# A change to a kernel

A Trainium2 kernel in Tile for eight cores. Each change is traced through the code before it is run; then its result is given, and at the end why.

## The inputs

From the reference program:

~~~python
D_MODEL = 1024
BATCH = 1
SEQ = 512
DEPTH = 1
CONV_DIM = 512
CONV_WIDTH = 31
GLA_HEADS = 4
GLA_DK = 128
GLA_DV = 256
GLA_LOWRANK = 16
GLA_TAU = 16.0
GLA_CHUNK = 64
QK_DIM = GLA_HEADS * GLA_DK
V_DIM = GLA_HEADS * GLA_DV
N_BRANCH = 2
N_GROUPS = 4
EXPERTS_PER_GROUP = 8
N_EXPERTS = N_GROUPS * EXPERTS_PER_GROUP
TOP_K = 2
D_EXPERT = 512
EPS = 1e-6
N_MOD = 6
IN_SIZES = (2 * CONV_DIM, QK_DIM, QK_DIM, V_DIM, V_DIM, GLA_LOWRANK, N_BRANCH * D_MODEL)
IN_DIM = 2 * CONV_DIM + 2 * QK_DIM + 2 * V_DIM + GLA_LOWRANK + N_BRANCH * D_MODEL
kernel_name = "hybrid_conv_gla_hmoe_adaln_block"
_drawn_inputs = setup_float32
def setup_float32(seed: int = 0) -> dict:
    key = jax.random.key(0)
    ks = jax.random.split(key, 32)
    f32 = jnp.float32
    L, D = DEPTH, D_MODEL
    def nrm(k, shape, scale):
        return jax.random.normal(k, shape, f32) * scale
    def gain(k, shape):
        return 1.0 + 0.05 * jax.random.normal(k, shape, f32)
    return {
        "x": jax.random.normal(ks[0], (BATCH, SEQ, D), f32),
        "c": jax.random.normal(ks[1], (BATCH, D), f32),
        "w_ada": nrm(ks[2], (L, D, N_MOD * D), 0.5 * D ** -0.5),
        "b_ada": nrm(ks[3], (L, N_MOD * D), 0.02),
        "g_norm1": gain(ks[4], (L, D)),
        "w_in": nrm(ks[5], (L, D, IN_DIM), D ** -0.5),
        "w_dw": nrm(ks[6], (L, CONV_WIDTH, 1, CONV_DIM), CONV_WIDTH ** -0.5),
        "b_dw": nrm(ks[7], (L, CONV_DIM), 0.02),
        "g_conv_ln": gain(ks[8], (L, CONV_DIM)),
        "b_conv_ln": nrm(ks[9], (L, CONV_DIM), 0.02),
        "w_conv_pw": nrm(ks[10], (L, CONV_DIM, D), CONV_DIM ** -0.5),
        "b_conv_pw": nrm(ks[11], (L, D), 0.02),
        "w_a2": nrm(ks[12], (L, GLA_LOWRANK, QK_DIM), GLA_LOWRANK ** -0.5),
        "b_a2": nrm(ks[13], (L, QK_DIM), 0.02),
        "g_gla_norm": gain(ks[14], (L, V_DIM)),
        "w_gla_o": nrm(ks[15], (L, V_DIM, D), V_DIM ** -0.5),
        "w_out": nrm(ks[16], (L, D, D), D ** -0.5),
        "g_norm2": gain(ks[17], (L, D)),
        "w_router_g": nrm(ks[18], (L, D, N_GROUPS), D ** -0.5),
        "b_router_g": nrm(ks[19], (L, N_GROUPS), 0.01),
        "w_router_e": nrm(ks[20], (L, D, N_EXPERTS), D ** -0.5),
        "b_router_e": nrm(ks[21], (L, N_EXPERTS), 0.01),
        "w1": nrm(ks[22], (L, N_EXPERTS, D, D_EXPERT), D ** -0.5),
        "w3": nrm(ks[23], (L, N_EXPERTS, D, D_EXPERT), D ** -0.5),
        "w2": nrm(ks[24], (L, N_EXPERTS, D_EXPERT, D), D_EXPERT ** -0.5),
        "w_ada_f": nrm(ks[25], (D, 2 * D), 0.5 * D ** -0.5),
        "b_ada_f": nrm(ks[26], (2 * D,), 0.02),
        "g_final": gain(ks[27], (D,)),
    }
def setup_float32(seed=0):
    import zlib
    import numpy as np
    out = dict(_drawn_inputs(seed))
    spreads = {}
    factors = {'b_ada': 3.148,
     'g_norm1': 4.174,
     'b_dw': 8.0,
     'g_conv_ln': 6.823,
     'b_conv_ln': 23.778,
     'b_conv_pw': 23.677,
     'b_a2': 8.0,
     'g_gla_norm': 7.477,
     'g_norm2': 3.353,
     'b_router_g': 8.0,
     'b_router_e': 31.064}
    for name, (base, spread) in spreads.items():
        noise = np.random.default_rng([zlib.crc32(name.encode()), seed]).standard_normal(out[name].shape)
        drawn = base * np.exp(spread * noise) if base else spread * noise
        out[name] = __import__('jax').numpy.asarray(drawn.astype(out[name].dtype))
    for name, factor in factors.items():
        out[name] = (out[name] * factor).astype(out[name].dtype)
    return out
def setup_inputs():
    return {k: jnp.asarray(v).astype(jnp.bfloat16) for k, v in setup_float32(0).items()}
~~~

## The kernel

This version passes the check below. Parts that the changes do not touch are left out, as marked.

~~~python
import numpy as np
import concourse.bass as bass
import concourse.tile as tile
from concourse import mybir
from concourse.replica_groups import CoreAddress, get_dma_mask_from_physical, logical_to_physical_core_id
F32, F16, BF = mybir.dt.float32, mybir.dt.float16, mybir.dt.bfloat16
AF = mybir.ActivationFunctionType
OP = mybir.AluOpType
G8 = [list(range(8))]
ALL = ("core_a", "core_b", "hbm")
D, S, CAP = 1024, 512, 64
EPS = 1e-6
def input_shard_spec():
    return {
        "c": (None, ALL),
        "w_ada": (None, ALL, None),
        "w_ada_f": (ALL, None),
        "w_dw": (None, None, None, ALL),
        "b_dw": (None, ALL),
        "g_conv_ln": (None, ALL),
        "b_conv_ln": (None, ALL),
        "w_conv_pw": (None, None, ALL),
# ... lines 23 to 31 left out
def _pack(cols, dt):
    off, parts, o = {}, [], 0
    for k, v in cols.items():
        off[k] = (o, v.shape[1])
        o += v.shape[1]
        parts.append(v)
    return np.concatenate(parts, 1).astype(dt), off
def _consts():
# ... lines 40 to 47 left out
    selv = np.zeros((128, 12))
    selv[np.arange(12), np.arange(12)] = 1
# ... lines 50 to 52 left out
    a = {
# ... lines 54 to 63 left out
        "pos": np.tile((np.arange(64)[:, None] < np.arange(64)[None, :]) * 1.0, (2, 2)),
        "iota": np.tile(np.arange(1, CAP + 1)[None, :], (128, 1)),
# ... lines 66 to 71 left out
class Pin:
    def __init__(self, eng, tc):
        self._e, self._tc = eng, tc
    def __getattr__(self, n):
        f = getattr(self._e, n)
        def g(*a, **k):
            r = f(*a, **k)
            if hasattr(r, "ins"):
                self._tc.keep_in_program_order(r)
            return r
        return g
def kernel(tc: tile.TileContext, ins: dict, outs: list) -> None:
    nc = tc.nc
    V, A, T, P, SP = (Pin(e, tc) for e in (nc.vector, nc.scalar, nc.tensor, nc.gpsimd, nc.sync))
# ... lines 86 to 90 left out
    pid = nc.sync.partition_id()
    head = pid // 2
# ... lines 93 to 98 left out
    ):
        def t(shape, dt, name, tag=None, bufs=1):
            return sb.tile(shape, dt, name=name, tag=tag or name, bufs=bufs)
        def tmp(name, p=128, dt=F32):
            return sb.tile([p, 512], dt, name=name, tag="tmp", bufs=8)
        def ps(shape, dt=F32, name="p"):
            return pp.tile(shape, dt, name=name, tag="ps", bufs=8)
        loads = []
        def after(load, what):
            tc.add_manual_dep(load.ins, what.ins.name, mybir.DependencyInfo(mybir.DependencyClass.Sync, mybir.DependencyReason.DATA), reason="order of exchanges and loads")
        def ld(out_, in_, window=4):
            r_ = SP.dma_start(out=out_, in_=in_)
            if window and len(loads) >= window:
                tc.add_manual_dep(r_.ins, loads[-window].ins.name, mybir.DependencyInfo(mybir.DependencyClass.Sync, mybir.DependencyReason.DATA), reason="paced")
            if window:
                loads.append(r_)
            return r_
# ... lines 116 to 124 left out
        fr = [u2a[:, 4 * i:4 * i + 4].rearrange("p a (b f) -> p (a b) f", b=2).bitcast(BF) for i in range(2)]
        mTr = t([128, 8, 64], F16, "mTr")
# ... lines 127 to 131 left out
        kA = {k: cA[:, o:o + n] for k, (o, n) in oA.items()}
        kB = {k: cB[:, o:o + n] for k, (o, n) in oB.items()}
        ident, ones = kA["ident"], kA["ones"]
# ... lines 135 to 137 left out
        b16 = t([20, 512], BF, "b16")
        vt = t([32, 128], BF, "vt")
        wa1p = t([128, 8, 32], BF, "wa1p")
        wa2f = t([128, 128], BF, "wa2f")
        eps = t([128, 1], F32, "eps")
        dm = t([1, 1], F32, "dm")
        def table(func):
            A.activation(out=dm[:], in_=eps[0:1], func=func)
# ... lines 146 to 152 left out
        w_in = ins["w_in"]
        def win(c0, n):
            return w_in[0, :, bass.ds(c0, n)].rearrange("(k p) f -> p k f", p=128)
        wqk = t([128, 8, 256], BF, "wqk", tag="w2_1")
        wv = t([128, 8, 256], BF, "wv", tag="w3_1")
        wcr = t([128, 2, 8, 128], BF, "wcr")
        wcg, wr_ = wcr[:, 0], wcr[:, 1]
# ... lines 160 to 169 left out
        P.dma_start(out=vt[8:9, :], in_=ins["g_gla_norm"][:, :])
        P.dma_start(out=vt[9:10, :], in_=ins["b_conv_pw"][:, :])
        for n_, k_ in enumerate(("b_dw", "g_conv_ln", "b_conv_ln")):
            P.dma_start(out=vt[10 + n_:11 + n_, :].rearrange("o (t f) -> o t f", t=2), in_=ins[k_].unsqueeze(1).to_broadcast([1, 2, 64]) if hasattr(ins[k_], "unsqueeze") else ins[k_][:, :].unsqueeze(1).to_broadcast([1, 2, 64]))
        P.dma_start(out=vt[16:32, 0:64], in_=ins["w_dw"][0, 0:31:2, 0, :])
        P.dma_start(out=vt[17:32, 64:128], in_=ins["w_dw"][0, 1:31:2, 0, :])
        cc_cm = tc.collective(replica_groups=G8, shared_outs=[x_[:] for x_ in shared], sems=16)
        cc = cc_cm.__enter__()
        sems = iter(cc.sems)
        def gather(dst, src, pat):
            s = next(sems)
            inc = cc.remote_dma_broadcast_einops(dst, src, remote_sem=s, repeat=pat)
            cc.wait_inc(s, inc, acquire=[dst])
        def a2a(dst, src, pat):
            s = next(sems)
            inc = cc.remote_dma_broadcast_einops(dst, src, remote_sem=s, rearrange=pat)
            cc.wait_inc(s, inc, acquire=[dst])
        wz = ps([128, 512], name="wz")
        def warm(n):
            for _ in range(n):
                T.matmul(wz[:], lhsT=ident, rhs=cA[:, 0:512], start=True, stop=True)
        warm(6)
        th = t([128, 1], F32, "cth")
        A.activation(out=th[:], in_=csb[:], func=AF.Tanh, scale=0.5)
        ch = t([128, 1], F32, "chalf")
        V.tensor_scalar(out=ch[:], in0=csb[:], scalar1=0.5, scalar2=None, op0=OP.mult)
        ca = t([128, 1], F32, "ca")
        V.scalar_tensor_tensor(out=ca[:], in0=th[:], scalar=1.0, in1=ch[:], op0=OP.add, op1=OP.mult)
        ca32 = t([128, 32], F16, "ca32")
        V.tensor_copy(out=ca32[:], in_=ca[:].to_broadcast([128, 32]))
        ARS = AF.Abs_reciprocal_sqrt
        def mod_partial(wt, dst, eng=None):
            pm = ps([128, 512], name="pm")
            for j in range(4):
                last = T.matmul(pm[32 * j:32 * j + 32, :], lhsT=ca32[:], rhs=wt[:, 512 * j:512 * j + 512], start=True, stop=True, tile_position=(0, 32 * j))
            if eng is V:
                V.tensor_copy(out=dst, in_=pm[:])
            else:
                A.copy(out=dst, in_=pm[:])
            return last
# ... lines 210 to 217 left out
        def norm(i):
            V.tensor_scalar(out=xn[:, i], in0=x_sb[:, i], scalar1=rsx[:, i:i + 1], scalar2=None, op0=OP.mult)
# ... lines 220 to 224 left out
        gather(modr[:], msrc[0:128:32, :], "R p f -> S (R p) f")
        ld(wa1p[:, :, 0:16], win(4096, 16), 0)
        first = ld(wqk[:, :, 0:128], win(head * 128 + 1024, 128), 0)
        after(first, gate)
        for j in range(4):
            ld(wa2f[32 * j:32 * j + 16, :], ins["w_a2"][0], 0)
        ld(wa2f[16:17, :], ins["b_a2"][:, :], 0)
        ld(wcg[:, :, 0:64], win(pid * 64, 64))
        ld(wcg[:, :, 64:128], win(pid * 64 + 512, 64))
        ld(wqk[:, :, 128:256], win(head * 128 + 1536, 128))
        ld(cB[:], cBd[:], 0)
        ld(wr_, win(pid * 128 + 3072, 128))
        ld(wv[:, :, 0:128], win(pid * 128 + 2048, 128))
        ld(wv[:, :, 128:256], win(oth * 128 + 2048, 128))
        sq_v(1)
        norm(0)
# ... lines 241 to 243 left out
        A.activation(out=xn[:, 1], in_=x_sb[:, 1], func=AF.Copy, scale=rsx[:, 1:2])
# ... lines 245 to 249 left out
        def transposes(i):
            for k in range(8):
                T.transpose(xT[k // 2][:, k % 2, 128 * i:128 * i + 128], xn[:, i, 128 * k:128 * k + 128], ident)
# ... lines 253 to 256 left out
        A.copy(out=vT[:], in_=pvt[:])
# ... lines 258 to 272 left out
        V.scalar_tensor_tensor(out=A1[:].rearrange("p (j i) -> p j i", j=2), in0=pv[:, 2:4, :], scalar=1.0, in1=g1s.rearrange("p (j i) -> p j i", j=2), op0=OP.add, op1=OP.mult)
        V.tensor_copy(out=sh1[:].rearrange("p (j i) -> p j i", j=2), in_=pv[:, 0:2, :])
# ... lines 275 to 281 left out
        V.tensor_scalar(out=lgh[:, 0:2], in0=vT[:, 11:13], scalar1=0.5, scalar2=None, op0=OP.mult)
        V.tensor_scalar(out=lgh[:, 2:3], in0=vT[:, 11:12], scalar1=-0.5, scalar2=None, op0=OP.mult)
        V.tensor_scalar(out=gh[:], in0=ggl, scalar1=0.5, scalar2=None, op0=OP.mult)
        msr = t([128, 3, 512], F32, "msr", tag="w2_0")
        V.memset(msr[0:1, 0, 0:1], 0.0)
        ld(wgt[:, :, 0:128], win(pid * 128 + 4112, 128))
        ld(wgt[:, :, 128:256], win(pid * 128 + 5136, 128))
        wpw = t([128, 8, 128], BF, "wpw")
        wgo = t([128, 8, 128], BF, "wgo")
        xo = t([128, 512], BF, "xo")
        wr = t([128, 8, 36], BF, "wr")
        brr = t([1, 36], BF, "brr")
        wa2x = t([128, 4096], BF, "wa2x", tag="w2_3")
        waf = t([128, 2048], BF, "waf", tag="w3_2")
        wo = [t([128, 4, 1024], BF, f"wo{i}", tag=["w2_2", "w3_3"][i]) for i in range(2)]
        w1t = [t([128, 8, 512], BF, f"w1_{e}") for e in range(2)]
        w3t = [t([128, 8, 512], BF, "w3_0"), None]
        w2t = [None] * 4
        def ld1(tile_, w, e):
            src = ins[w][0, e].rearrange("(k p) f -> p k f", p=128)
            k_, f_ = src.shape[1:]
            for j in range(k_):
                for c in range(0, f_, 512):
                    ld(tile_[:, j, c:c + 512], src[:, j, c:c + 512], 7)
        for j in range(4):
            ld(wa2x[:, 1024 * j:1024 * j + 1024], ins["w_ada"][0, :, 2048 + 1024 * j:3072 + 1024 * j])
        for j in range(2):
            ld(waf[:, 1024 * j:1024 * j + 1024], ins["w_ada_f"][:, 1024 * j:1024 * j + 1024])
        ld(b16[12:16, :], ins["b_ada_f"].rearrange("(k f) -> k f", f=512), 0)
        ld(b16[16:18, :], ins["g_norm2"].rearrange("o (k f) -> (o k) f", f=512), 0)
        ld(b16[18:20, :], ins["g_final"].rearrange("(k f) -> k f", f=512), 0)
        for th_ in range(2):
            ld(wpw[64 * th_:64 * th_ + 64], ins["w_conv_pw"][0].rearrange("(r p) f -> p r f", p=64))
        ld(wgo[:], ins["w_gla_o"][0].rearrange("(r p) f -> p r f", p=128))
        for i in range(2):
            for j in range(4):
                for c in range(0, 1024, 512):
                    ld(wo[i][:, j, c:c + 512], ins["w_out"][0, 512 * i + 128 * j:512 * i + 128 * j + 128, c:c + 512], 7)
        for hf in range(2):
            ld(xo[64 * hf:64 * hf + 64, :], ins["x"][0, bass.ds(pid * 64, 64), 512 * hf:512 * hf + 512], 0)
        ld(wr[:, :, 0:4], ins["w_router_g"][0].rearrange("(k p) f -> p k f", p=128), 0)
        ld(wr[:, :, 4:36], ins["w_router_e"][0].rearrange("(k p) f -> p k f", p=128), 0)
        ld(brr[:, 0:4], ins["b_router_g"][:, :], 0)
        ld(brr[:, 4:36], ins["b_router_e"][:, :], 0)
        ld1(w1t[0], "w1", 0)
        ld1(w3t[0], "w3", 0)
        ld1(w1t[1], "w1", 1)
# ... lines 329 to 346 left out
        expert_loads = loads[-96:]
        def projT(w, c0, name, order=range(8), mid=None):
            p_ = ps([128, 512], name=name)
            for n_, k in enumerate(order):
                T.matmul(p_[:], lhsT=w[:, k, c0:c0 + 128], rhs=uT[:, k], start=(n_ == 0), stop=(n_ == 7))
                if n_ == 3 and mid is not None:
                    mid()
            return p_
# ... lines 355 to 361 left out
        A.activation(out=a1[:], in_=pa[:], func=AF.Identity, bias=kA["e16"])
        pg = ps([128, 4, 128], name="pg")
        ls = t([128, 4, 128], F16, "ls")
        def decay_logits():
            for i in range(4):
                T.matmul(pg[:, i], lhsT=a1[:, 128 * i:128 * i + 128], rhs=wa2f[:], start=True, stop=True)
        pc = projT(wcg, 0, "pc", mid=decay_logits)
        A.activation(out=ls[:], in_=pg[:], func=AF.Softplus, scale=-1.0)
        table(AF.Exp)
        sg = tmp("sg", 64)
        A.activation(out=sg[:], in_=pc[64:128, :], func=AF.Tanh, scale=0.5)
        V.scalar_tensor_tensor(out=zp[0:64, 30:542], in0=sg[:], scalar=1.0, in1=pc[0:64, :], op0=OP.add, op1=OP.mult)
        dg = t([128, 16, 64], F16, "dg")
        P.tensor_tensor(out=dg[:], in0=kA["dident"].unsqueeze(1).to_broadcast([128, 16, 64]), in1=vT[:, 16:32].unsqueeze(2).to_broadcast([128, 16, 64]), op=OP.mult)
        P.tensor_copy(out=zp[64:128, 31:543], in_=zp[0:64, 30:542])
# ... lines 377 to 391 left out
        V.tensor_copy(out=bsm[:], in_=pb[:, :, 63:64])
        c2s = (slice(0, 2), slice(2, 4))
        for c2 in c2s:
# ... lines 395 to 397 left out
        A.activation(out=e1[:, 0:2], in_=bc[:, 0:2], func=AF.Exp)
        A.activation(out=e2[:, 0:2], in_=bc[:, 0:2], func=AF.Exp, scale=-1.0)
        A.activation(out=el, in_=prv[:], func=AF.Exp)
        A.activation(out=e1[:, 2:4], in_=bc[:, 2:4], func=AF.Exp)
        A.activation(out=e2[:, 2:4], in_=bc[:, 2:4], func=AF.Exp, scale=-1.0)
        A.activation(out=em[:, 0].unsqueeze(2), in_=bsm[:], func=AF.Exp)
        A.activation(out=em[:, 1].unsqueeze(2), in_=pb[:, :, 127:128], func=AF.Exp)
# ... lines 405 to 413 left out
        for c2 in c2s:
# ... lines 415 to 417 left out
        A.activation(out=zc[:], in_=pz[:], func=AF.Identity, scale=0.5, bias=bdw)
        zq = t([128, 256], BF, "zq")
        A.activation(out=zq[:], in_=zc[:], func=AF.Square)
        V.tensor_tensor(out=klt[:], in0=pkt[:], in1=el, op=OP.mult)
# ... lines 422 to 425 left out
        V.tensor_tensor(out=aT[:], in0=pat[:], in1=kA["mask"].unsqueeze(1).to_broadcast([128, 4, 128]), op=OP.mult)
# ... lines 427 to 434 left out
        idb = t([128, 128], BF, "idb")
        P.tensor_copy(out=idb[:], in_=ident)
        iotaM = t([128, CAP, 32], F16, "iotaM")
        P.tensor_copy(out=iotaM[:], in_=kA["iota"].unsqueeze(2).to_broadcast([128, CAP, 32]))
# ... lines 439 to 460 left out
        A.copy(out=st[:], in_=pst[:])
        V.tensor_copy(out=u0, in_=pu[:, 0])
# ... lines 463 to 466 left out
        P.tensor_tensor(out=va[:], in0=muv, in1=muv, op=OP.mult)
        P.tensor_tensor(out=va[:], in0=ex2, in1=va[:], op=OP.subtract)
        P.tensor_scalar(out=va[:], in0=va[:], scalar1=0.0, scalar2=EPS, op0=OP.max, op1=OP.add)
        V.tensor_scalar(out=ny[:].bitcast(I32), in0=va[:].bitcast(I32), scalar1=1, scalar2=None, op0=OP.logical_shift_right)
        V.tensor_scalar(out=ny[:].bitcast(I32), in0=ny[:].bitcast(I32), scalar1=-1, scalar2=0x5F3759DF, op0=OP.mult, op1=OP.add)
# ... lines 472 to 476 left out
        P.tensor_tensor(out=y8[:, 4:8], in0=muv, in1=y8[:, 0:4], op=OP.mult)
        A.activation(out=Ts[0], in_=pu[:, 0], func=AF.Copy, scale=emm[:, 1:2])
        V.scalar_tensor_tensor(out=Ss[:, 0], in0=u0, scalar=eml[:, 1:2], in1=pu[:, 1], op0=OP.mult, op1=OP.add)
        A.activation(out=Ts[1], in_=Ss[:, 0], func=AF.Copy, scale=emm[:, 2:3])
        V.scalar_tensor_tensor(out=Ss[:, 1], in0=Ss[:, 0], scalar=eml[:, 2:3], in1=pu2[:], op0=OP.mult, op1=OP.add)
        A.activation(out=Ts[2], in_=Ss[:, 1], func=AF.Copy, scale=emm[:, 3:4])
        pr = projT(wr_, 0, "pr")
        ths = tmp("ths")
        A.activation(out=ths[:], in_=pr[:], func=AF.Tanh, scale=0.5)
        sr = tmp("sr")
        V.scalar_tensor_tensor(out=sr[:], in0=ths[:], scalar=1.0, in1=pr[:], op0=OP.add, op1=OP.mult)
        po = [ps([128, 4, 128], name=f"po{h_}") for h_ in range(2)]
        plm = ps([128, 2, 256], name="plm")
        def po_half(h_):
            hs_ = slice(128 * h_, 128 * h_ + 128)
            for i in range(4):
                if h_ == 1 and i == 2:
                    ln_rows()
                T.matmul(po[h_][:, i], lhsT=v[:, i, hs_], rhs=aT[:, i], start=True, stop=(i == 0))
                if i > 0:
                    T.matmul(po[h_][:, i], lhsT=Ts[i - 1][:, hs_], rhs=qe[:, i], start=False, stop=True)
        def ln_rows():
            for si in range(2):
                for i in range(4):
                    th_ = i // 2
                    T.matmul(plm[64 * th_:64 * th_ + 64, si, 128 * (i % 2):128 * (i % 2) + 128], lhsT=ident[0:8, 4 * si + i:4 * si + i + 1].to_broadcast([8, 64]), rhs=yT[:], start=True, stop=True, tile_position=(0, 64 * th_))
# ... lines 503 to 507 left out
        A.copy(out=yT[:], in_=pyT[:])
# ... lines 509 to 512 left out
        A.activation(out=o2[:, 0], in_=po[0].rearrange("p c i -> p (c i)"), func=AF.Square)
        A.activation(out=o2[:, 1], in_=po[1].rearrange("p c i -> p (c i)"), func=AF.Square)
        zn = t([128, 256], F16, "zn")
        zb = t([128, 256], F16, "zb")
        V.scalar_tensor_tensor(out=zn[:], in0=zc[:], scalar=lgh[:, 0:1], in1=plm[:, 0], op0=OP.mult, op1=OP.mult)
# ... lines 518 to 520 left out
        tz = t([128, 256], F16, "tz")
        A.activation(out=tz[:], in_=zn[:], func=AF.Tanh, bias=lgh[:, 1:2])
        table(ARS)
        zz = t([128, 256], F16, "zz")
        V.scalar_tensor_tensor(out=zz[:], in0=tz[:], scalar=1.0, in1=zb[:], op0=OP.add, op1=OP.mult)
        gather(zall, zz[:], "R p f -> S p R f")
        pss = ps([128, 512], name="pss")
        for h_ in range(2):
            T.matmul(pss[:], lhsT=ones, rhs=o2[:, h_], start=(h_ == 0), stop=(h_ == 1))
        rsb = tmp("rsb")
        og = t([128, 2, 256], F16, "og")
        for th_ in range(2):
            cs = slice(256 * th_, 256 * th_ + 256)
            A.activation(out=rsb[:, cs], in_=pss[:, cs], func=ARS, scale=1.0 / 256, bias=eps[:])
            V.scalar_tensor_tensor(out=og[:, th_], in0=ogf[:, cs], scalar=gh[:], in1=rsb[:, cs], op0=OP.mult, op1=OP.mult)
# ... lines 536 to 545 left out
        for b in (1, 0):
            pgt = projT(wgt, 128 * b, "pgt")
            tg = tmp(f"tg{b}")
            A.activation(out=tg[:], in_=pgt[:], func=AF.Tanh, scale=0.5)
            g_ = t([128, 512], F16, f"gt{b}")
            V.tensor_scalar(out=g_[:], in0=tg[:], scalar1=0.5, scalar2=0.5, op0=OP.mult, op1=OP.add)
            gt.insert(0, g_)
        vecs = {}
        vnames = ["ga1", "sh2", "sc2", "ga2", "shf", "scf"]
        def mod_vec(n, gain=False):
            vi = vnames.index(n)
            def rows(dst, lhs, rhs):
                for hf in range(2):
                    T.matmul(dst[64 * hf:64 * hf + 64, :], lhsT=lhs(hf), rhs=rhs, start=True, stop=True, tile_position=(0, 64 * hf))
            pm = ps([128, 512], name="pvec")
            rows(pm, lambda hf: kA["selv"][0:64, 2 * vi + hf:2 * vi + hf + 1].to_broadcast([64, 64]), mhl[:])
            vecs[n] = t([128, 512], F32, "v_" + n)
            A.copy(out=vecs[n][:], in_=pm[:])
            if gain:
                q = 16 if n == "sc2" else 18
                pg_ = ps([128, 512], name="pgn")
                rows(pg_, lambda hf: ident[0:20, q + hf:q + hf + 1].to_broadcast([20, 64]), b16[:])
                V.scalar_tensor_tensor(out=vecs[n][:], in0=vecs[n][:], scalar=1.0, in1=pg_[:], op0=OP.add, op1=OP.mult)
        mm1 = tmp("mm1")
        mm2 = tmp("mm2")
        mT = t([128, 512], F16, "mT", tag="lns")
        halves = (slice(0, 256), slice(256, 512))
        pyc = [ps([128, 256], name=f"pyc{th_}") for th_ in range(2)]
        for r in range(8):
# ... lines 575 to 579 left out
        for th_, c2 in enumerate(halves):
# ... lines 581 to 583 left out
            V.tensor_tensor(out=mm2[:, c2], in0=pyg[:], in1=gt[1][:, c2], op=OP.mult)
            V.tensor_tensor(out=mT[:, c2], in0=mm1[:, c2], in1=mm2[:, c2], op=OP.add)
        a2a(mTr[:], mT[:].rearrange("p (s f) -> p s f", s=8), "R p S f -> S p R f")
        table(ARS)
        mod_vec("ga1")
        mod_vec("sc2", True)
        mod_vec("sh2")
        warm(4)
        pmt = ps([128, 4, 12], name="pmt")
        for j in range(4):
            T.matmul(pmt[:, j], lhsT=mhl[:, 128 * j:128 * j + 128], rhs=kA["selv"][0:64, :], start=True, stop=True)
        shT = t([128, 2, 8], F16, "shT")
        shv = pmt.rearrange("p j r -> p r j")[:, 2:4, :]
        V.tensor_copy(out=shT[:, 0].rearrange("p (r j) -> p r j", r=2), in_=shv)
        V.tensor_tensor(out=shT[:, 1].rearrange("p (r j) -> p r j", r=2), in0=shv, in1=shT[:, 0].rearrange("p (r j) -> p r j", r=2), op=OP.subtract)
        plc = ps([128, 36], name="plc")
        T.matmul(plc[:], lhsT=ones[0:1, :], rhs=brr[:], start=True, stop=False)
        for i in range(2):
            for k in range(8):
                T.matmul(plc[:], lhsT=shT[:, i, k:k + 1].to_broadcast([128, 128]), rhs=wr[:, k, :], start=False, stop=(i == 1 and k == 7))
        lgc = t([128, 36], F32, "lgc")
        V.tensor_copy(out=lgc[:], in_=plc[:])
        py = ps([128, 512], name="py")
        for k in range(8):
            for hf in range(2):
                T.matmul(py[64 * hf:64 * hf + 64, :], lhsT=mTr[:, k], rhs=wo[k // 4][:, k % 4, 512 * hf:512 * hf + 512], start=(k == 0), stop=(k == 7), tile_position=(0, 64 * hf))
        h = t([128, 512], F32, "h", tag="junk")
        u2 = t([128, 512], F16, "u2")
        sq2 = t([128, 2], F32, "sq2")
        pr2 = ps([128, 1], name="prr")
        for i, cs in enumerate(halves):
            V.tensor_tensor(out=h[:, cs], in0=py[:, cs], in1=vecs["ga1"][:, cs], op=OP.mult)
            V.tensor_tensor(out=h[:, cs], in0=h[:, cs], in1=xo[:, cs], op=OP.add)
            A.activation(out=junk2[:, cs], in_=h[:, cs], func=AF.Square, accum_out=sq2[:, i:i + 1])
            T.matmul(pr2[:], lhsT=kB["pair"], rhs=sq2[:, i:i + 1], start=(i == 0), stop=(i == 1))
        hs16 = t([128, 512], F16, "hs16")
        for cs in halves:
            V.tensor_tensor(out=hs16[:, cs], in0=h[:, cs], in1=vecs["sc2"][:, cs], op=OP.mult)
        put = ps([128, 4, 128], F16, name="put")
        for j in range(4):
            T.transpose(put[:, j], hs16[:, 128 * j:128 * j + 128], ident)
        u2T = t([128, 4, 128], F16, "u2T")
        A.copy(out=u2T[:, 0:2], in_=put[:, 0:2])
        rs2 = t([128, 1], F32, "rs2")
        A.activation(out=rs2[:], in_=pr2[:], func=ARS, scale=1.0 / D, bias=eps[:])
        A.copy(out=u2T[:, 2:4], in_=put[:, 2:4])
        table(AF.Exp)
        V.scalar_tensor_tensor(out=u2[:], in0=hs16[:], scalar=rs2[:], in1=vecs["sh2"][:], op0=OP.mult, op1=OP.add)
        gather(u2r, u2[:], "R p f -> S p R f")
        u2_sent = cc.last_trigger
        pl_ = ps([128, 36], name="plg")
        for n_, k in enumerate((0, 4, 1, 5, 2, 6, 3, 7)):
            for half in range(2):
                T.matmul(pl_[64 * half:64 * half + 64, :], lhsT=u2T[:, k % 4, 64 * (k // 4):64 * (k // 4) + 64], rhs=wr[:, k, :], start=(n_ == 0), stop=(n_ == 7), tile_position=(0, 64 * half))
        lg = t([128, 36], F32, "lg")
        V.scalar_tensor_tensor(out=lg[:], in0=pl_[:], scalar=rs2[:], in1=lgc[:], op0=OP.mult, op1=OP.add)
        gm = t([128, 8], F32, "gm")
        V.tensor_reduce(out=gm[:, 0:1], in_=lg[:, 0:4], axis=mybir.AxisListType.X, op=OP.max)
        bigm = t([128, 4], F32, "bigm")
        V.tensor_scalar(out=bigm[:], in0=lg[:, 0:4], scalar1=gm[:, 0:1], scalar2=-1e30, op0=OP.is_lt, op1=OP.mult)
        lem = t([128, 4, 8], F32, "lem")
        V.tensor_tensor(out=lem[:], in0=lg[:, 4:36].rearrange("p (g e) -> p g e", g=4), in1=bigm[:].unsqueeze(2).to_broadcast([128, 4, 8]), op=OP.add)
        V.tensor_scalar(out=gm[:, 1:2], in0=gm[:, 0:1], scalar1=-1.0, scalar2=None, op0=OP.mult)
        lemf = lem[:].rearrange("p g e -> p (g e)")
        mx = t([128, 8], F32, "mx")
        V.max(out=mx[:], in_=lemf)
        eg = t([128, 4], F32, "eg")
        A.activation(out=eg[:], in_=lg[:, 0:4], func=AF.Exp, bias=gm[:, 1:2], accum_out=gm[:, 2:3])
        nv = t([128, 1], F32, "nv")
        V.tensor_scalar(out=nv[:], in0=mx[:, 0:1], scalar1=-1.0, scalar2=None, op0=OP.mult)
        ee = t([128, 32], F32, "ee")
        A.activation(out=ee[:], in_=lemf, func=AF.Exp, bias=nv[:])
        den = t([128, 3], F32, "den")
        em2 = t([128, 32], F32, "em2")
        V.scalar_tensor_tensor(out=em2[:], in0=lemf, scalar=mx[:, 1:2], in1=ee[:], op0=OP.is_ge, op1=OP.mult, accum_out=den[:, 0:1])
        V.tensor_tensor(out=den[:, 1:2], in0=den[:, 0:1], in1=gm[:, 2:3], op=OP.mult)
        recip = V.reciprocal(out=den[:, 2:3], in_=den[:, 1:2])
        comb = t([128, 32], F32, "comb")
        V.tensor_scalar(out=comb[:], in0=em2[:], scalar1=den[:, 2:3], scalar2=None, op0=OP.mult)
        a2a(cbr[:], comb[:].rearrange("p (s e) -> p s e", s=8), "R p S e -> S p R e")
        after(expert_loads[46], u2_sent)
        after(expert_loads[47], recip)
        g2s = t([128, 2, 2, 256], F16, "g2s")
        for hf in range(2):
            pg2 = ps([128, 2, 256], name="pg2")
            c_ = 2 * vnames.index("ga2") + hf
            T.matmul(pg2.rearrange("p a b -> p (a b)"), lhsT=kA["selv"][0:64, c_:c_ + 1].to_broadcast([64, 128]), rhs=mhl[:], start=True, stop=True)
            A.copy(out=g2s[:, :, hf], in_=pg2[:])
        mod_vec("shf")
        mod_vec("scf", True)
        hh = t([128, 2, 512], BF, "hh", tag="qe")
        P.tensor_copy(out=hh[:, 0], in_=h[:])
        P.tensor_tensor(out=hh[:, 1], in0=h[:], in1=hh[:, 0], op=OP.subtract)
        warm(9)
        cbf = cbr[:].rearrange("p r e -> p (r e)")
        mk = t([128, 32], F16, "mk")
        V.tensor_scalar(out=mk[:], in0=cbf, scalar1=0.0, scalar2=None, op0=OP.is_gt)
        ppos = ps([128, 32], name="ppos")
        T.matmul(ppos[:], lhsT=kA["pos"][0:64, :], rhs=mk[0:64, :], start=True, stop=False)
        for r in range(1, 8):
            T.matmul(ppos[:, 4 * r:32], lhsT=ones[0:64, :], rhs=mk[0:64, 0:32 - 4 * r], start=False, stop=(r == 7))
        posm = t([128, 32], F16, "posm")
        V.scalar_tensor_tensor(out=posm[:], in0=ppos[:], scalar=1.0, in1=mk[:], op0=OP.add, op1=OP.mult)
        Pm = t([128, CAP, 32], F16, "Pm", tag="uT")
        warm(4)
        for rg in (slice(0, 16), slice(16, 32)):
            V.tensor_tensor(out=Pm[:, :, rg], in0=iotaM[:, :, rg], in1=posm[:, rg].unsqueeze(1).to_broadcast([128, CAP, 16]), op=OP.is_equal)
        c16r = t([128, 32], F16, "c16r")
        V.tensor_copy(out=c16r[:], in_=cbf)
        Pw = t([128, 32, CAP], F16, "Pw", tag="iotaM")
        Pr = Pm[:].rearrange("p s (r e) -> p r e s", r=8)
        pcn = ps([1, 32], name="pcn")
        T.matmul(pcn[:], lhsT=ones[0:64, 0:1], rhs=mk[0:64, :], start=True, stop=True)
        cn4 = t([1, 4], F32, "cn4")
        cni = t([1, 5], mybir.dt.int32, "cni")
        V.tensor_reduce(out=cn4[:], in_=pcn[:].rearrange("p (r e) -> p e r", r=8), axis=mybir.AxisListType.X, op=OP.add)
        V.tensor_reduce(out=cni[:, 4:5], in_=cn4[:], axis=mybir.AxisListType.X, op=OP.max)
        V.tensor_copy(out=cni[:, 0:4], in_=cn4[:])
# ... lines 702 to 713 left out
        PT = t([128, 2, 8, 64], F16, "PT", tag="dg")
        def up(e):
            ph = ps([128, 2, 4, 64], name="ph")
            for a_, wt in ((0, w1t[e]), (1, w3t[e])):
                for f in range(4):
                    for k in range(8):
                        T.matmul(ph[:, a_, f], lhsT=wt[:, k, 128 * f:128 * f + 128], rhs=xg[:, k, 64 * e:64 * e + 64], start=(k == 0), stop=(k == 7))
            tt = tmp("tt")[:, 0:256].rearrange("p (f s) -> p f s", f=4)
            sl = tmp("sl")[:, 0:256].rearrange("p (f s) -> p f s", f=4)
            A.activation(out=tt, in_=ph[:, 0], func=AF.Tanh, scale=0.5)
            V.scalar_tensor_tensor(out=sl, in0=tt, scalar=1.0, in1=ph[:, 0], op0=OP.add, op1=OP.mult)
            V.scalar_tensor_tensor(out=hid[:, e], in0=sl, scalar=0.5, in1=ph[:, 1], op0=OP.mult, op1=OP.mult)
# ... lines 726 to 746 left out
            def bank(p, dt=F32):
                turn[0] += 1
                bk = banks[turn[0] % 3]
                return (bk[:] if dt is F32 else bk[:].bitcast(dt))[0:p]
# ... lines 751 to 796 left out
        def down(q):
            for c2 in range(2):
                pe_ = ps([128, 2, 256], name="pye")
                for f in range(4):
                    for j in range(2):
                        e = 2 * q + j
                        w_ = w2t[e][:, f].rearrange("p (h c x) -> p c h x", h=2, c=2)[:, c2]
                        T.matmul(pe_[64 * j:64 * j + 64], lhsT=hid[:, e, f], rhs=w_, start=(f == 0), stop=(f == 3), tile_position=(0, 64 * j))
                V.tensor_tensor(out=ye[:, q, c2], in0=pe_[:], in1=g2s[:, c2], op=OP.mult)
# ... lines 806 to 843 left out
        table(ARS)
        warm(4)
        prf = ps([128, 1], name="prf")
        for c2 in range(2):
            cs = slice(256 * c2, 256 * c2 + 256)
            pyt = ps([128, 256], name="pyt")
            for i in range(2):
                T.matmul(pyt[:], lhsT=idb[:], rhs=hh[:, i, cs], start=(i == 0), stop=False)
            for r in range(8):
                T.matmul(pyt[:], lhsT=idb[:], rhs=yr[c2][:, r], start=False, stop=(r == 7))
            A.activation(out=junk2[:, cs], in_=pyt[:], func=AF.Square, accum_out=sqf[:, c2:c2 + 1])
            V.tensor_tensor(out=h2[:, cs], in0=pyt[:], in1=vecs["scf"][:, cs], op=OP.mult)
        for c2 in range(2):
            T.matmul(prf[:], lhsT=kB["pair"], rhs=sqf[:, c2:c2 + 1], start=(c2 == 0), stop=(c2 == 1))
        rsf = t([128, 1], F32, "rsf")
        A.activation(out=rsf[:], in_=prf[:], func=ARS, scale=1.0 / D, bias=eps[:])
        fins = []
        for c2 in range(2):
            cs = slice(256 * c2, 256 * c2 + 256)
            fin = t([128, 256], BF, "fin", bufs=2)
            V.scalar_tensor_tensor(out=fin[:], in0=h2[:, cs], scalar=rsf[:], in1=vecs["shf"][:, cs], op0=OP.mult, op1=OP.add)
            fins.append(fin)
        fsem = [next(sems) for _ in range(2)]
        for arm in tc.SwitchCoreId([mybir.EngineType.Pool], n=128):
            me = arm.logical % 8
            phys = [logical_to_physical_core_id(arm.logical - me + r, arm.node_id_4) for r in range(8)]
            root = CoreAddress.from_physical(phys[0])
            masks = [get_dma_mask_from_physical(phys[r], phys[0]) for r in range(1, 8)]
            for c2 in range(2):
                if me:
                    cc.remote_dma(fr[c2][:, me], fins[c2][:], remote_sem=fsem[c2], pid=root.pnc, routing_id=root.rid, dma_engine_mask=masks[me - 1])
                else:
                    cc.wait_inc(fsem[c2], sum(bin(m_).count("1") for m_ in masks), acquire=[fr[c2]])
        o3 = out[0].rearrange("(r p) f -> p r f", p=64)
        for c2 in range(2):
            for hf in range(2):
                (SP, A)[hf].dma_start(out=o3[:, 0, 512 * hf + 256 * c2:512 * hf + 256 * c2 + 256], in_=fins[c2][64 * hf:64 * hf + 64])
        for c2 in range(2):
            for hf in range(2):
                (SP, A)[hf].dma_start(out=o3[:, 1:8, 512 * hf + 256 * c2:512 * hf + 256 * c2 + 256], in_=fr[c2][64 * hf:64 * hf + 64, 1:8])
        cc_cm.__exit__(None, None, None)
~~~

## The check

Each version is built for the chip and then run in the instruction-level simulator with its race detector on. The run must end, and the outputs must be finite and agree with the reference within bounds. A version can fail by a data race, a semaphore race, a deadlock, NaN or inf, wrong values, a read of memory that it has not written, or a refusal by the build. The simulator fills memory that was never written with NaN and refuses most reads of bytes that still belong to an earlier tile. Tile gives a tile its slot at its first write; tiles of one tag take their slots in the order in which the code first writes them, while other ready work may be reordered; a deadlock over slots is found when the kernel is built.

## Change 1, to the kernel above

~~~diff
--- before.py
+++ after.py
@@ -226,12 +226,14 @@
         ld(wa1p[:, :, 0:16], win(4096, 16), 0)
         first = ld(wqk[:, :, 0:128], win(head * 128 + 1024, 128), 0)
         after(first, gate)
-        for j in range(4):
+        ld(wcg[:, :, 0:64], win(pid * 64, 64))
+        ld(wcg[:, :, 64:128], win(pid * 64 + 512, 64))
+        for j in range(2):
+            ld(wa2f[32 * j:32 * j + 16, :], ins["w_a2"][0], 0)
+        ld(wqk[:, :, 128:256], win(head * 128 + 1536, 128))
+        for j in range(2, 4):
             ld(wa2f[32 * j:32 * j + 16, :], ins["w_a2"][0], 0)
         ld(wa2f[16:17, :], ins["b_a2"][:, :], 0)
-        ld(wcg[:, :, 0:64], win(pid * 64, 64))
-        ld(wcg[:, :, 64:128], win(pid * 64 + 512, 64))
-        ld(wqk[:, :, 128:256], win(head * 128 + 1536, 128))
         ld(cB[:], cBd[:], 0)
         ld(wr_, win(pid * 128 + 3072, 128))
         ld(wv[:, :, 0:128], win(pid * 128 + 2048, 128))
@@ -290,6 +292,8 @@
         wgo = t([128, 8, 128], BF, "wgo")
         xo = t([128, 512], BF, "xo")
         wr = t([128, 8, 36], BF, "wr")
+        wre = t([128, 8, 32], BF, "wre")
+        wrg = t([128, 8, 4], BF, "wrg")
         brr = t([1, 36], BF, "brr")
         wa2x = t([128, 4096], BF, "wa2x", tag="w2_3")
         waf = t([128, 2048], BF, "waf", tag="w3_2")
@@ -307,9 +311,13 @@
             ld(wa2x[:, 1024 * j:1024 * j + 1024], ins["w_ada"][0, :, 2048 + 1024 * j:3072 + 1024 * j])
         for j in range(2):
             ld(waf[:, 1024 * j:1024 * j + 1024], ins["w_ada_f"][:, 1024 * j:1024 * j + 1024])
-        ld(b16[12:16, :], ins["b_ada_f"].rearrange("(k f) -> k f", f=512), 0)
-        ld(b16[16:18, :], ins["g_norm2"].rearrange("o (k f) -> (o k) f", f=512), 0)
-        ld(b16[18:20, :], ins["g_final"].rearrange("(k f) -> k f", f=512), 0)
+        small = [(b16[12:16, :], ins["b_ada_f"].rearrange("(k f) -> k f", f=512)), (b16[16:18, :], ins["g_norm2"].rearrange("o (k f) -> (o k) f", f=512)), (b16[18:20, :], ins["g_final"].rearrange("(k f) -> k f", f=512))]
+        for h_ in range(2):
+            small.append((wre[:, 4 * h_:4 * h_ + 4], ins["w_router_e"][0].rearrange("(h p j) f -> h p j f", h=2, j=4)[h_]))
+            small.append((wrg[:, 4 * h_:4 * h_ + 4], ins["w_router_g"][0].rearrange("(h p j) f -> h p j f", h=2, j=4)[h_]))
+        small += [(brr[:, 0:4], ins["b_router_g"][:, :]), (brr[:, 4:36], ins["b_router_e"][:, :])]
+        small += [(xo[64 * hf:64 * hf + 64, :], ins["x"][0, bass.ds(pid * 64, 64), 512 * hf:512 * hf + 512]) for hf in range(2)]
+        small = iter(small)
         for th_ in range(2):
             ld(wpw[64 * th_:64 * th_ + 64], ins["w_conv_pw"][0].rearrange("(r p) f -> p r f", p=64))
         ld(wgo[:], ins["w_gla_o"][0].rearrange("(r p) f -> p r f", p=128))
@@ -317,12 +325,10 @@
             for j in range(4):
                 for c in range(0, 1024, 512):
                     ld(wo[i][:, j, c:c + 512], ins["w_out"][0, 512 * i + 128 * j:512 * i + 128 * j + 128, c:c + 512], 7)
-        for hf in range(2):
-            ld(xo[64 * hf:64 * hf + 64, :], ins["x"][0, bass.ds(pid * 64, 64), 512 * hf:512 * hf + 512], 0)
-        ld(wr[:, :, 0:4], ins["w_router_g"][0].rearrange("(k p) f -> p k f", p=128), 0)
-        ld(wr[:, :, 4:36], ins["w_router_e"][0].rearrange("(k p) f -> p k f", p=128), 0)
-        ld(brr[:, 0:4], ins["b_router_g"][:, :], 0)
-        ld(brr[:, 4:36], ins["b_router_e"][:, :], 0)
+                    for d_, s_ in [next(small, (None, None))]:
+                        if d_ is not None:
+                            ld(d_, s_, 0)
+        assert next(small, None) is None
         ld1(w1t[0], "w1", 0)
         ld1(w3t[0], "w3", 0)
         ld1(w1t[1], "w1", 1)
@@ -524,6 +530,8 @@
         zz = t([128, 256], F16, "zz")
         V.scalar_tensor_tensor(out=zz[:], in0=tz[:], scalar=1.0, in1=zb[:], op0=OP.add, op1=OP.mult)
         gather(zall, zz[:], "R p f -> S p R f")
+        P.tensor_copy(out=wr[:, :, 4:36], in_=wre[:])
+        P.tensor_copy(out=wr[:, :, 0:4], in_=wrg[:])
         pss = ps([128, 512], name="pss")
         for h_ in range(2):
             T.matmul(pss[:], lhsT=ones, rhs=o2[:, h_], start=(h_ == 0), stop=(h_ == 1))
@@ -552,7 +560,7 @@
             gt.insert(0, g_)
         vecs = {}
         vnames = ["ga1", "sh2", "sc2", "ga2", "shf", "scf"]
-        def mod_vec(n, gain=False):
+        def mod_vec(n, gain=False, late=False):
             vi = vnames.index(n)
             def rows(dst, lhs, rhs):
                 for hf in range(2):
@@ -565,7 +573,8 @@
                 q = 16 if n == "sc2" else 18
                 pg_ = ps([128, 512], name="pgn")
                 rows(pg_, lambda hf: ident[0:20, q + hf:q + hf + 1].to_broadcast([20, 64]), b16[:])
-                V.scalar_tensor_tensor(out=vecs[n][:], in0=vecs[n][:], scalar=1.0, in1=pg_[:], op0=OP.add, op1=OP.mult)
+                scale = lambda: V.scalar_tensor_tensor(out=vecs[n][:], in0=vecs[n][:], scalar=1.0, in1=pg_[:], op0=OP.add, op1=OP.mult)
+                return scale if late else scale()
         mm1 = tmp("mm1")
         mm2 = tmp("mm2")
         mT = t([128, 512], F16, "mT", tag="lns")
@@ -588,10 +597,14 @@
         mod_vec("ga1")
         mod_vec("sc2", True)
         mod_vec("sh2")
-        warm(4)
+        warm(3)
+        py = ps([128, 512], name="py")
+        for k in range(8):
+            for hf in range(2):
+                T.matmul(py[64 * hf:64 * hf + 64, :], lhsT=mTr[:, k], rhs=wo[k // 4][:, k % 4, 512 * hf:512 * hf + 512], start=(k == 0), stop=(k == 7), tile_position=(0, 64 * hf))
         pmt = ps([128, 4, 12], name="pmt")
         for j in range(4):
-            T.matmul(pmt[:, j], lhsT=mhl[:, 128 * j:128 * j + 128], rhs=kA["selv"][0:64, :], start=True, stop=True)
+            T.matmul(pmt[:, j], lhsT=mhl[:, j:512:4], rhs=kA["selv"][0:64, :], start=True, stop=True)
         shT = t([128, 2, 8], F16, "shT")
         shv = pmt.rearrange("p j r -> p r j")[:, 2:4, :]
         V.tensor_copy(out=shT[:, 0].rearrange("p (r j) -> p r j", r=2), in_=shv)
@@ -603,10 +616,6 @@
                 T.matmul(plc[:], lhsT=shT[:, i, k:k + 1].to_broadcast([128, 128]), rhs=wr[:, k, :], start=False, stop=(i == 1 and k == 7))
         lgc = t([128, 36], F32, "lgc")
         V.tensor_copy(out=lgc[:], in_=plc[:])
-        py = ps([128, 512], name="py")
-        for k in range(8):
-            for hf in range(2):
-                T.matmul(py[64 * hf:64 * hf + 64, :], lhsT=mTr[:, k], rhs=wo[k // 4][:, k % 4, 512 * hf:512 * hf + 512], start=(k == 0), stop=(k == 7), tile_position=(0, 64 * hf))
         h = t([128, 512], F32, "h", tag="junk")
         u2 = t([128, 512], F16, "u2")
         sq2 = t([128, 2], F32, "sq2")
@@ -617,20 +626,19 @@
             A.activation(out=junk2[:, cs], in_=h[:, cs], func=AF.Square, accum_out=sq2[:, i:i + 1])
             T.matmul(pr2[:], lhsT=kB["pair"], rhs=sq2[:, i:i + 1], start=(i == 0), stop=(i == 1))
         hs16 = t([128, 512], F16, "hs16")
-        for cs in halves:
-            V.tensor_tensor(out=hs16[:, cs], in0=h[:, cs], in1=vecs["sc2"][:, cs], op=OP.mult)
+        for cs, eng in zip(halves, (P, V)):
+            eng.tensor_tensor(out=hs16[:, cs], in0=h[:, cs], in1=vecs["sc2"][:, cs], op=OP.mult)
         put = ps([128, 4, 128], F16, name="put")
         for j in range(4):
-            T.transpose(put[:, j], hs16[:, 128 * j:128 * j + 128], ident)
+            T.transpose(put[:, j], hs16[:, j:512:4], ident)
         u2T = t([128, 4, 128], F16, "u2T")
-        A.copy(out=u2T[:, 0:2], in_=put[:, 0:2])
         rs2 = t([128, 1], F32, "rs2")
         A.activation(out=rs2[:], in_=pr2[:], func=ARS, scale=1.0 / D, bias=eps[:])
+        A.copy(out=u2T[:, 0:2], in_=put[:, 0:2])
         A.copy(out=u2T[:, 2:4], in_=put[:, 2:4])
         table(AF.Exp)
         V.scalar_tensor_tensor(out=u2[:], in0=hs16[:], scalar=rs2[:], in1=vecs["sh2"][:], op0=OP.mult, op1=OP.add)
         gather(u2r, u2[:], "R p f -> S p R f")
-        u2_sent = cc.last_trigger
         pl_ = ps([128, 36], name="plg")
         for n_, k in enumerate((0, 4, 1, 5, 2, 6, 3, 7)):
             for half in range(2):
@@ -638,43 +646,36 @@
         lg = t([128, 36], F32, "lg")
         V.scalar_tensor_tensor(out=lg[:], in0=pl_[:], scalar=rs2[:], in1=lgc[:], op0=OP.mult, op1=OP.add)
         gm = t([128, 8], F32, "gm")
+        warm(8)
         V.tensor_reduce(out=gm[:, 0:1], in_=lg[:, 0:4], axis=mybir.AxisListType.X, op=OP.max)
+        V.tensor_scalar(out=gm[:, 1:2], in0=gm[:, 0:1], scalar1=-1.0, scalar2=None, op0=OP.mult)
         bigm = t([128, 4], F32, "bigm")
         V.tensor_scalar(out=bigm[:], in0=lg[:, 0:4], scalar1=gm[:, 0:1], scalar2=-1e30, op0=OP.is_lt, op1=OP.mult)
+        eg = t([128, 4], F32, "eg")
+        A.activation(out=eg[:], in_=lg[:, 0:4], func=AF.Exp, bias=gm[:, 1:2], accum_out=gm[:, 2:3])
         lem = t([128, 4, 8], F32, "lem")
         V.tensor_tensor(out=lem[:], in0=lg[:, 4:36].rearrange("p (g e) -> p g e", g=4), in1=bigm[:].unsqueeze(2).to_broadcast([128, 4, 8]), op=OP.add)
-        V.tensor_scalar(out=gm[:, 1:2], in0=gm[:, 0:1], scalar1=-1.0, scalar2=None, op0=OP.mult)
         lemf = lem[:].rearrange("p g e -> p (g e)")
         mx = t([128, 8], F32, "mx")
         V.max(out=mx[:], in_=lemf)
-        eg = t([128, 4], F32, "eg")
-        A.activation(out=eg[:], in_=lg[:, 0:4], func=AF.Exp, bias=gm[:, 1:2], accum_out=gm[:, 2:3])
-        nv = t([128, 1], F32, "nv")
-        V.tensor_scalar(out=nv[:], in0=mx[:, 0:1], scalar1=-1.0, scalar2=None, op0=OP.mult)
-        ee = t([128, 32], F32, "ee")
-        A.activation(out=ee[:], in_=lemf, func=AF.Exp, bias=nv[:])
-        den = t([128, 3], F32, "den")
+        w2nd = t([128, 1], F32, "w2nd")
+        A.activation(out=w2nd[:], in_=mx[:, 0:1], func=AF.Exp, scale=-1.0, bias=mx[:, 1:2])
+        top = t([128, 2, 32], F32, "top")
+        for i in range(2):
+            masked = V.tensor_scalar(out=top[:, i], in0=lemf, scalar1=mx[:, i:i + 1], scalar2=None, op0=OP.is_ge)
+            if i == 0:
+                after(expert_loads[46], masked)
+        V.reciprocal(out=gm[:, 3:4], in_=gm[:, 2:3])
+        den = t([128, 1], F32, "den")
         em2 = t([128, 32], F32, "em2")
-        V.scalar_tensor_tensor(out=em2[:], in0=lemf, scalar=mx[:, 1:2], in1=ee[:], op0=OP.is_ge, op1=OP.mult, accum_out=den[:, 0:1])
-        V.tensor_tensor(out=den[:, 1:2], in0=den[:, 0:1], in1=gm[:, 2:3], op=OP.mult)
-        recip = V.reciprocal(out=den[:, 2:3], in_=den[:, 1:2])
+        V.scalar_tensor_tensor(out=em2[:], in0=top[:, 1], scalar=w2nd[:], in1=top[:, 0], op0=OP.mult, op1=OP.max, accum_out=den[:])
         comb = t([128, 32], F32, "comb")
-        V.tensor_scalar(out=comb[:], in0=em2[:], scalar1=den[:, 2:3], scalar2=None, op0=OP.mult)
+        V.reciprocal(out=den[:], in_=den[:])
+        V.tensor_scalar(out=comb[:], in0=em2[:], scalar1=den[:], scalar2=gm[:, 3:4], op0=OP.mult, op1=OP.mult)
         a2a(cbr[:], comb[:].rearrange("p (s e) -> p s e", s=8), "R p S e -> S p R e")
-        after(expert_loads[46], u2_sent)
-        after(expert_loads[47], recip)
-        g2s = t([128, 2, 2, 256], F16, "g2s")
-        for hf in range(2):
-            pg2 = ps([128, 2, 256], name="pg2")
-            c_ = 2 * vnames.index("ga2") + hf
-            T.matmul(pg2.rearrange("p a b -> p (a b)"), lhsT=kA["selv"][0:64, c_:c_ + 1].to_broadcast([64, 128]), rhs=mhl[:], start=True, stop=True)
-            A.copy(out=g2s[:, :, hf], in_=pg2[:])
-        mod_vec("shf")
-        mod_vec("scf", True)
         hh = t([128, 2, 512], BF, "hh", tag="qe")
         P.tensor_copy(out=hh[:, 0], in_=h[:])
         P.tensor_tensor(out=hh[:, 1], in0=h[:], in1=hh[:, 0], op=OP.subtract)
-        warm(9)
         cbf = cbr[:].rearrange("p r e -> p (r e)")
         mk = t([128, 32], F16, "mk")
         V.tensor_scalar(out=mk[:], in0=cbf, scalar1=0.0, scalar2=None, op0=OP.is_gt)
@@ -685,11 +686,19 @@
         posm = t([128, 32], F16, "posm")
         V.scalar_tensor_tensor(out=posm[:], in0=ppos[:], scalar=1.0, in1=mk[:], op0=OP.add, op1=OP.mult)
         Pm = t([128, CAP, 32], F16, "Pm", tag="uT")
-        warm(4)
+        g2s = t([128, 2, 2, 256], F16, "g2s")
+        for hf in range(2):
+            pg2 = ps([128, 2, 256], name="pg2")
+            c_ = 2 * vnames.index("ga2") + hf
+            T.matmul(pg2.rearrange("p a b -> p (a b)"), lhsT=kA["selv"][0:64, c_:c_ + 1].to_broadcast([64, 128]), rhs=mhl[:], start=True, stop=True)
+            A.copy(out=g2s[:, :, hf], in_=pg2[:])
+        mod_vec("shf")
+        finish_scf = mod_vec("scf", True, late=True)
         for rg in (slice(0, 16), slice(16, 32)):
             V.tensor_tensor(out=Pm[:, :, rg], in0=iotaM[:, :, rg], in1=posm[:, rg].unsqueeze(1).to_broadcast([128, CAP, 16]), op=OP.is_equal)
         c16r = t([128, 32], F16, "c16r")
         V.tensor_copy(out=c16r[:], in_=cbf)
+        finish_scf()
         Pw = t([128, 32, CAP], F16, "Pw", tag="iotaM")
         Pr = Pm[:].rearrange("p s (r e) -> p r e s", r=8)
         pcn = ps([1, 32], name="pcn")
@@ -844,11 +853,13 @@
         table(ARS)
         warm(4)
         prf = ps([128, 1], name="prf")
+        pyts = [ps([128, 256], name=f"pyt{c2}") for c2 in range(2)]
+        for c2, cs in enumerate(halves):
+            for i in range(2):
+                T.matmul(pyts[c2][:], lhsT=idb[:], rhs=hh[:, i, cs], start=(i == 0), stop=False)
         for c2 in range(2):
             cs = slice(256 * c2, 256 * c2 + 256)
-            pyt = ps([128, 256], name="pyt")
-            for i in range(2):
-                T.matmul(pyt[:], lhsT=idb[:], rhs=hh[:, i, cs], start=(i == 0), stop=False)
+            pyt = pyts[c2]
             for r in range(8):
                 T.matmul(pyt[:], lhsT=idb[:], rhs=yr[c2][:, r], start=False, stop=(r == 7))
             A.activation(out=junk2[:, cs], in_=pyt[:], func=AF.Square, accum_out=sqf[:, c2:c2 + 1])
@@ -860,8 +871,8 @@
         fins = []
         for c2 in range(2):
             cs = slice(256 * c2, 256 * c2 + 256)
-            fin = t([128, 256], BF, "fin", bufs=2)
-            V.scalar_tensor_tensor(out=fin[:], in0=h2[:, cs], scalar=rsf[:], in1=vecs["shf"][:, cs], op0=OP.mult, op1=OP.add)
+            fin = fr[c2][:, 0]
+            V.scalar_tensor_tensor(out=fin, in0=h2[:, cs], scalar=rsf[:], in1=vecs["shf"][:, cs], op0=OP.mult, op1=OP.add)
             fins.append(fin)
         fsem = [next(sems) for _ in range(2)]
         for arm in tc.SwitchCoreId([mybir.EngineType.Pool], n=128):
@@ -871,14 +882,11 @@
             masks = [get_dma_mask_from_physical(phys[r], phys[0]) for r in range(1, 8)]
             for c2 in range(2):
                 if me:
-                    cc.remote_dma(fr[c2][:, me], fins[c2][:], remote_sem=fsem[c2], pid=root.pnc, routing_id=root.rid, dma_engine_mask=masks[me - 1])
+                    cc.remote_dma(fr[c2][:, me], fins[c2], remote_sem=fsem[c2], pid=root.pnc, routing_id=root.rid, dma_engine_mask=masks[me - 1])
                 else:
-                    cc.wait_inc(fsem[c2], sum(bin(m_).count("1") for m_ in masks), acquire=[fr[c2]])
+                    cc.wait_inc(fsem[c2], sum(bin(m_).count("1") for m_ in masks), acquire=[fr[c2][:, 1:8]])
         o3 = out[0].rearrange("(r p) f -> p r f", p=64)
         for c2 in range(2):
             for hf in range(2):
-                (SP, A)[hf].dma_start(out=o3[:, 0, 512 * hf + 256 * c2:512 * hf + 256 * c2 + 256], in_=fins[c2][64 * hf:64 * hf + 64])
-        for c2 in range(2):
-            for hf in range(2):
-                (SP, A)[hf].dma_start(out=o3[:, 1:8, 512 * hf + 256 * c2:512 * hf + 256 * c2 + 256], in_=fr[c2][64 * hf:64 * hf + 64, 1:8])
+                (SP, A)[hf].dma_start(out=o3[:, :, 512 * hf + 256 * c2:512 * hf + 256 * c2 + 256], in_=fr[c2][64 * hf:64 * hf + 64])
         cc_cm.__exit__(None, None, None)
~~~

### Trace

1. Hunks in order.
 - Early loads: `wcg`, `wa2f` and `wqk` are reordered.
 - New tiles are `wre` [128,8,32] and `wrg` [128,8,4].
 - Small loads become the iterator `small`, issued inside the `wo` loop.
 - Pool copies `wre`/`wrg` into `wr` after `gather(zall…)`.
 - `mod_vec` gains `late`.
 - `py` moves ahead of `pmt`; `pmt` and the `put` transposes read with stride 4.
 - Half of `hs16` moves to Pool.
 - The router algebra is rewritten; waits on `u2_sent` and `recip` go, and `masked` arrives.
 - `g2s`, `shf` and `scf` move after `posm`.
 - The two `pyt` tiles are now allocated together and started early.
 - `fin` becomes `fr[c2][:, 0]`; the acquire and output DMAs change.

2. Early loads. The windowed order stays wcg, wcg, wqk, wr_, wv, wv, so `loads[-window]` names the same loads. The `wa2f` pieces use window 0 and cover rows 0–15, 32–47, 64–79, 96–111 and row 16, as before. What fills the other rows is left out, and the change does not alter those rows.

3. Does `small` empty? It holds 3 + 4 + 2 + 2 = 11 entries. The loop asks 2·4·2 = 16 times; trips 0–10 issue one each and trips 11–15 get `(None, None)`. The assert holds. All use window 0, so `loads` is unchanged. An expert has 8 + 8 + 8 loads, four experts 96, which agrees with `loads[-96:]`.

4. Do the router rows match the strided columns? `wre[:, 4h+j]` at partition p holds row 512h+4p+j, from `"(h p j) f -> h p j f"`. `put[:, j]` from `hs16[:, j:512:4]` puts column 4p+j at partition p, with half hf in columns 64hf onward. The router takes `u2T[:, k % 4, 64 * (k // 4):…]` with `wr[:, k]`, so k = 4h+j names row 512h+4p+j on both sides. For k=0 that is row 4p, for k=5 row 512+4p+1, for k=7 row 512+4p+3. For the shift, `mhl[:, j:512:4]` gives the same 4p+j, and `"p (r j)"` gives k = 4r+j. The three agree. Each slice has 128 elements ending at 508+j, at most 511.

5. Who writes `wr`? Two Pool copies fill columns 4:36 and 0:4 for all eight k, before `plc` and `plg` read. Source and target are SBUF, so the PSUM ban on GpSimd is not touched. Can Pool block on a load that itself needs Pool later? The `wre` loads sit on SP before the first expert load; `wa2x`, `waf` and `wo` ahead of them carry no printed wait on work after `zall`. The load held by `after(expert_loads[46], masked)` is later in SP order. No cycle is formed.

6. PSUM slots around `py`. From `py` through `plg` the tiles are wz, py, pmt, plc, prr, put, plg. That is under 8 banks. `pmt` is released after the second `shT` write, `plc` after `lgc`. Each `py` half has its own quadrants and its own start at k=0. The `mTr` wait stays in front of T by the acquire of the a2a. No slot cycle appears.

7. Pool on `hs16[:, 0:256]`: `h` and `vecs["sc2"]` are SBUF F32, and the output is SBUF F16. V writes 256:512. Each transpose now reads both halves, and Tile's tracked writes order them. The 2-byte transpose outputs are 128 contiguous elements per j, starting at even offsets, so the word-pair rule of the Trainium skill's PSUM page is met.

8. Router values. `w2nd` = exp(−mx0 + mx1). `top[:,0]` marks the best, `top[:,1]` the best two. `em2` = max(top1·w2nd, top0): 1 at the best, w2nd at the second, 0 elsewhere. Does `accum_out` still sum with `op1=OP.max`? The old line used `op1=OP.mult` on a row mostly zero and needed a sum; a fold by op1 would have given 0 there and an infinite reciprocal. So the fold is not op1 itself in that line; for max the printed lines show no other rule. With a sum, `den` = 1 + w2nd, and comb = em2/den·1/gm2, equal to the old quotient after dividing out exp(0). `gm[:, 3:4]` is written before use, and both pointer scalars are F32.

9. The waits. `after(expert_loads[46], masked)` holds SP until a V instruction. `masked` needs mx, lg, wr, brr, py and xo, all loaded before expert load 46. Removing the hold on load 47 takes away pacing; the bytes of reused slots are still covered by Tile's release of the earlier tile. SP cannot wait for itself here.

10. Late `scf`. `pgn` stays live across the two `Pm` writes; the next printed bank is `pcn`, after `finish_scf()`. Live: wz, perhaps ppos, pg2, pvec, pgn. The scaled `vecs["scf"]` is first read at `h2`, far later. `g2s` is written before the traced `down`.

11. Final `pyts`: two accumulation groups open together, but in separate tiles and so separate banks; a second start cannot clear the first's bits. `hh` is written by Pool well before. With wz and prf this is four banks; what lines 806–843 still hold is left out.

12. `fin` in `fr`. `fr[i]` is [128, 8, 256] BF over `u2a[:, 4*i:4*i+4]`; slot 0 is the first 512 bytes. Does a remote write meet it? Senders have me = 1..7 and write `fr[c2][:, me]`; the local V write is slot 0. Disjoint bytes. Earlier readers of `u2a` are ordered by Tile before V. The send reads slot 0 after V wrote it. The root acquires `1:8`, and the output DMA reads 0 from V and 1:8 from the acquire. Shapes: `o3[:, :, 256]` and the source are both 64×8×256. On cores other than the root, slots 1–7 hold gathered `u2`, written data, and their output DMA read these before too.

13. Space: wre and wrg add 576 bytes per partition, two `fin` buffers give back 1024, and the router tiles change by little.

14. Weighing: no fault follows from any printed line. The riskiest access is V's write into shared `u2a`, closed by `fr[c2][:, me]` with me nonzero and `acquire=[fr[c2][:, 1:8]]`. The remaining doubts are the accumulation under max and left-out users of removed names. The forecast is a pass.

Verdict before the run: it passes the check (chance of passing: 83 in 100).

### Result

The version passed the check.

## Why change 1 passed

A near version was refused by the build:

~~~text
AssertionError: tensor_scalar on nc.gpsimd: op0=divide and op1=divide must each be one of bypass, add, subtract, mult, max, min, is_equal, is_gt, is_ge, is_le, is_lt, the Pool engine's TENSOR_SCALAR op set (neuron-cc: NCC_IXCG966 "Instruction engine check failed (Pool)"; a bit-vector op pair is a Vector-engine-only form there, NCC_IBIR766). not_equal and the bit-vector ops run on nc.vector.tensor_scalar; divide, pow, mod and abs_max on neither engine's tensor_scalar
~~~

From that version to this one:

~~~diff
--- before.py
+++ after.py
@@ -666,9 +666,11 @@
             if i == 0:
                 after(expert_loads[46], masked)
+        V.reciprocal(out=gm[:, 3:4], in_=gm[:, 2:3])
         den = t([128, 1], F32, "den")
         em2 = t([128, 32], F32, "em2")
         V.scalar_tensor_tensor(out=em2[:], in0=top[:, 1], scalar=w2nd[:], in1=top[:, 0], op0=OP.mult, op1=OP.max, accum_out=den[:])
         comb = t([128, 32], F32, "comb")
-        P.tensor_scalar(out=comb[:], in0=em2[:], scalar1=den[:], scalar2=gm[:, 2:3], op0=OP.divide, op1=OP.divide)
+        V.reciprocal(out=den[:], in_=den[:])
+        V.tensor_scalar(out=comb[:], in0=em2[:], scalar1=den[:], scalar2=gm[:, 3:4], op0=OP.mult, op1=OP.mult)
         a2a(cbr[:], comb[:].rearrange("p (s e) -> p s e", s=8), "R p S e -> S p R e")
         hh = t([128, 2, 512], BF, "hh", tag="qe")
~~~

The place that could most easily have broken is the last router step, where `comb` is normalised by two per-partition values. The near version wrote it as `P.tensor_scalar(... op0=OP.divide, op1=OP.divide)`, and the build refused it: the message says divide is outside the Pool engine's TENSOR_SCALAR op set, and that it runs on "neither engine's tensor_scalar", so moving the line to `V` alone would not have been enough.

The passing version turns both divisions into products. `V.reciprocal(out=gm[:, 3:4], in_=gm[:, 2:3])` and `V.reciprocal(out=den[:], in_=den[:])` make the inverses, and `V.tensor_scalar(... op0=OP.mult, op1=OP.mult)` applies them. The deciding rule comes from the message.

The values also hold: `em2` is 1 at the best expert, `w2nd` at the second and 0 elsewhere, so its sum equals the old `den[:, 0:1]`, where the best expert's exponential was already 1. The old factor `gm[:, 2:3]` now enters through its reciprocal `gm[:, 3:4]`.

At the output, V writes slot 0 of `fr`, while peers write `fr[c2][:, me]` only for nonzero `me`, and `acquire=[fr[c2][:, 1:8]]` orders the root's read of the rest.

On a chip. No chip run of this version is shown, and a pass in the simulator leaves that open.

The trace in hindsight. The forecast was right. Step 8 decided it: it checked the algebra and that `gm[:, 3:4]` is written before use, though it never asked whether the ops of `tensor_scalar` are legal. That `accum_out` also sums under `op1=OP.max` was assumed there from the old `op1=OP.mult` line, which does not show it; the pass within bounds supports the sum in the simulator. Step 12 goes beyond the printed lines in "On cores other than the root, slots 1–7 hold gathered `u2`, written data": `yr` and the lines that use `u2a` late are not printed, so what those slots hold there is not shown. Step 12's "their output DMA read these before too" is right. Steps 2, 10 and 11 leaned in part on left-out lines; the result settles the doubt about removed names, since the build went through.

To carry over. When a change rewrites a normalisation or moves it between Pool and Vector, check each ALU op against that engine's set for that instruction: here divide is legal in neither engine's `tensor_scalar`, and a reciprocal followed by multiplies is accepted.
